# A change to a kernel

A Trainium2 kernel in raw Bass. Each change is traced through the code before it is run; then its result is given, and at the end why.

## The inputs

From the reference program:

~~~python
D_MODEL = 1024
BATCH = 1
SEQ = 256
DEPTH = 2
D_CONV = D_MODEL // 2
D_POOL = D_MODEL // 2
CONV_K = 31
POOL_WINDOWS = (2, 4, 8, 16)
N_POOL_GROUPS = len(POOL_WINDOWS)
POOL_GROUP = D_POOL // N_POOL_GROUPS
POOL_OUT_GROUP = D_MODEL // N_POOL_GROUPS
N_BRANCHES = 2
D_IN = 2 * D_CONV + D_POOL + N_BRANCHES * D_MODEL
N_EXPERT_GROUPS = 4
EXPERTS_PER_GROUP = 8
N_EXPERTS = N_EXPERT_GROUPS * EXPERTS_PER_GROUP
TOP_K = 2
D_EXPERT = D_MODEL // 4
N_MOD = 6
EPS = 1e-6
HEAD_DIM = 64
DIFF_HEADS = 4
DIFF_VDIM = 2 * HEAD_DIM
SB_HEADS = 8
DIFF_WIDTH = DIFF_HEADS * DIFF_VDIM
SB_WIDTH = SB_HEADS * HEAD_DIM
MIX_WIDTH = DIFF_WIDTH + SB_WIDTH
DIFF_QK = DIFF_HEADS * 2 * HEAD_DIM
SB_QK = SB_HEADS * HEAD_DIM
IN_WIDTH = 2 * DIFF_QK + DIFF_WIDTH + 2 * SB_QK + SB_WIDTH
Q_BLOCK = 128
PEER_HEADS = 8
N_KEYS = 128
N_EXPERTS_2 = N_KEYS * N_KEYS
PEER_TOPK = 16
HALF_Q = 128
QUERY_DIM = 2 * HALF_Q
TOKEN_CHUNK = 128
DEEPNORM_ALPHA = (2.0 * DEPTH) ** 0.25
LN_EPS = 1e-5
def setup_inputs(seed=0):
    out = dict(first_inputs(seed))
    for name, value in second_inputs(seed + 1).items():
        if name != "x":
            out[name + "_2"] = value
    return out
def setup_inputs(seed=0):
    import zlib
    import numpy as np
    out = dict(_drawn_inputs(seed))
    spreads = {}
    factors = {'conv_b': 3.312,
     'conv_ln_g': 2.701,
     'conv_ln_b': 4.582,
     'b_conv_out': 3.813,
     'b_router_group': 4.485,
     'b_router_expert': 4.693,
     'subln_g_2': 5.442}
    for name, (base, spread) in spreads.items():
        noise = np.random.default_rng([zlib.crc32(name.encode()), seed]).standard_normal(out[name].shape)
        drawn = base * np.exp(spread * noise) if base else spread * noise
        out[name] = __import__('jax').numpy.asarray(drawn.astype(out[name].dtype))
    for name, factor in factors.items():
        out[name] = (out[name] * factor).astype(out[name].dtype)
    return out
~~~

## The kernel

This version passes the check below. Parts that the changes do not touch are left out, as marked.

~~~python
import math
from contextlib import ExitStack
import concourse.bass as bass
import numpy as np
from concourse import mybir
F32 = mybir.dt.float32
BF16 = mybir.dt.bfloat16
F32R = mybir.dt.float32r
U32 = mybir.dt.uint32
I32 = mybir.dt.int32
ALU = mybir.AluOpType
ACT = mybir.ActivationFunctionType
AX = mybir.AxisListType
P = 128
D = 1024
T = 256
L = 2
KC = D // P
TH = T // P
CK = 31
DCONV = 512
CC = DCONV // P
# ... lines 23 to 34 left out
SLOTS = 3
TILE = 2048
HALF = TILE // 2
IN_T, POOL_T, CONV_T, OUT_T = 14, 1, 2, 4
J_IN = 0
J_POOL = J_IN + IN_T
# ... lines 41 to 47 stand in the diff
J_WO = IN2_T
J_WQ = J_WO + WO_T
J_KEY = J_WQ + WQ_T
J_U = J_KEY + KEY_T
J_V = J_U + U_T
# ... lines 53 to 58 stand in the diff
assert MOE_HOME + MOE_RING + MOE_X == MOE_SLOTS
WINDOWS = 2 * T + P
BLOCKS = [((3, 0, 128),),
# ... lines 62 to 92 left out
    at, out = 0, []
# ... lines 94 to 138 left out
ADA_SLOTS = 4
# ... lines 140 to 155 left out
LB = 3
UN_POOL, UN_CONV, UN_OUT, UN_ROUT = 14, 18, 22, 26
UNITS1 = 27
UN_WO, UN_WQ, UN_SC, UN_U = 12, 16, 24, 32
# ... lines 160 to 165 left out
    at, out = 0, {}
# ... lines 167 to 176 left out
def program(nc, w_ada, wstream, w_moe, x_in, params1, params2, consts, inv_count, out):
    ctx = ExitStack()
    with ctx:
        def sb(name, shape, dt=F32):
            return ctx.enter_context(nc.sbuf_tensor(name, shape, dt))
        def sem(name):
            return ctx.enter_context(nc.semaphore(name))
# ... lines 184 to 207 left out
        REGION = nc.sbuf_usable_end // 32 * 32 - 4 * 2 * KC * T
# ... lines 209 to 215 left out
        ada_home = nc.alloc_sbuf_tensor_at("ada_home", [P, 2, TILE], F32, offset=REGION)
        x_hi, x_lo = x_parts[:, 0], x_parts[:, 1]
# ... lines 218 to 221 left out
            return t[:, a:b]
        def area(at, n):
            return arena[:, at:at + n, :]
# ... lines 225 to 231 stand in the diff
        MEAN, RSTD = area(16, 1), area(18, 1)
        GA, GB = area(24, 8), area(32, 8)
        YA, YB = area(40, 8), area(48, 8)
        MIX, TMP1 = YA, GA
        VPAD = flat(64, 5)[:, 0:CC * (T + CK - 1)].rearrange("p (c t) -> p c t", c=CC)
        UP, CV = area(69, 4), area(73, 4)
        PPAD = [flat(77 + 5 * i, 5)[:, 0:CC * (T + 16)].rearrange("p (c t) -> p c t", c=CC) for i in range(4)]
        PLD = area(97, 4)
        CVN, CVS = area(116, 4), area(120, 4)
# ... lines 241 to 298 left out
        lin = [ctx.enter_context(nc.psum_tensor(f"lin{i}", [P, 512], F32))[:, :] for i in range(LB - 1)]
# ... lines 300 to 306 left out
        slot_free = [sem(f"slot_free{i}") for i in range(SLOTS)]
# ... lines 308 to 311 left out
        half_done = sem("half_done")
        first_loaded = [sem(f"first_loaded{k}") for k in range(KC // 2)]
        ada_loaded = [sem(f"ada_loaded{i}") for i in range(ADA_SLOTS)]
        ada_free = [sem(f"ada_free{i}") for i in range(ADA_SLOTS)]
# ... lines 316 to 327 left out
        lin_free = sem("lin_free")
# ... lines 329 to 332 left out
        pooled_ready, mixed_ready = sem("pooled_ready"), sem("mixed_ready")
# ... lines 334 to 349 left out
        x_hi_ready, x_lo_ready = sem("x_hi_ready"), sem("x_lo_ready")
# ... lines 351 to 373 left out
        def ada_groups_of(l):
            first, last = ada_range(l)
# ... lines 376 to 378 left out
        def _(sp):
# ... lines 380 to 382 left out
            def ada_tile(n):
                s = n % ADA_SLOTS
                sp.wait_ge(ada_free[s], n // ADA_SLOTS + 1)
                sp.dma_start(ada_slot[s], w_ada[KC + n]).then_inc(ada_loaded[s], 16)
            def block1_tile(l, j):
                s = j % SLOTS
                turn = l * (TILES1 // SLOTS) + j // SLOTS
                sp.wait_ge(slot_free[s], turn + 1)
                sp.dma_start(slot[s][:, :], wstream[turn * SLOTS + s]).then_inc(w_loaded[s], 16)
            def stream(first, n):
                with sp.Fori(0, n) as i:
                    for s in range(SLOTS):
                        sp.wait_ge(slot_free[s], first + i + 1)
                        sp.dma_start(slot[s][:, :], wstream[(first + i) * SLOTS + s]).then_inc(w_loaded[s], 16)
            def expert_tile(l, i, at):
# ... lines 398 to 401 left out
                elif i < MOE_SLOTS and s >= MOE_HOME:
                    sp.wait_ge(slot_free[s - MOE_HOME], (l + 1) * (TILES1 // SLOTS) + 1)
                sp.dma_start(moe_slot[s], w_moe[at]).then_inc(moe_loaded[s], 16)
            for l in range(L):
                first, last = ada_range(l)
# ... lines 407 to 419 left out
                for s in range(ADA_SLOTS):
                    sp.wait_ge(ada_free[s], last // ADA_SLOTS + 1)
                sp.wait_ge(mixed_ready, l + 1)
# ... lines 423 to 430 left out
            sp.wait_ge(slot_free[0], TILES // SLOTS + 1)
# ... lines 432 to 481 left out
        def _(pe):
# ... lines 483 to 497 left out
                    last.then_inc(stat_out, 1)
            def linear(count, j, rhs, unit, base_unit, chunks=None):
# ... lines 500 to 511 stand in the diff
                pe.sem_inc(slot_free[s], 1)
            for s in range(MOE_SLOTS):
# ... lines 514 to 520 stand in the diff
            pe.wait_ge(wide_ready, 1)
            zero_row = zeros[:, 0:1].to_broadcast([P, 512])
            def keep_going(bank, n):
                for _ in range(n):
                    mm(bank, zeros[:, :], zero_row, start=True, stop=True)
# ... lines 526 to 528 left out
            def half_tile(rings, c, j0, pairs, outs, closed, x_low=None, x_first=False, x_high=None, close=None):
                pe.wait_ge(hi_ready, pairs * 2 + c + 1)
                hi, lo = w_hi[c % 2], w_lo[c % 2]
                def add(out_, w, x, start, stop):
                    a, b = (x, w) if x_first else (w, x)
                    return mm(out_, a, b, start=start, stop=stop)
                for out_, terms in outs:
                    for i, (cols_, x) in enumerate(terms):
                        if x_high is not None and i % 2 == 0:
                            pe.wait_ge(x_high[0], x_high[1] + (i // 2 + 1))
                        add(out_, hi[:, cols_], x[0], start=(closed and i == 0), stop=False)
                if x_low is not None:
                    pe.wait_ge(*x_low)
                for out_, terms in outs:
                    for cols_, x in terms:
                        last = add(out_, hi[:, cols_], x[1], start=False, stop=False)
                last.then_inc(hi_used, 1)
                if c % 2 == 0:
                    pe.wait_ge(split_ready, pairs + c // 2 + 2)
                else:
                    j = j0 + c // 2
                    pe.wait_ge(slot_free[j % SLOTS], rings + j // SLOTS + 2)
                for out_, terms in outs:
                    for i, (cols_, x) in enumerate(terms):
                        last = add(out_, lo[:, cols_], x[0], start=False, stop=(closed and i == len(terms) - 1))
                    if close is not None:
                        if out_ is outs[-1][0]:
                            last.then_inc(half_done, 1)
                        mm(out_, zeros[:, :], zero_row, start=False, stop=True).then_inc(close, 1)
                if close is None:
                    last.then_inc(half_done, 1)
            def gather_bank(k):
                return acc[:, k % 7, :] if k % 7 < 4 else lin[k % 7 - 4]
            def whole_x(k):
                return slice(k * P, (k + 1) * P), (x_hi[:, k, :], x_lo[:, k, :])
# ... lines 564 to 577 left out
            def ada_tiles(first, last):
                for n in range(first, last):
                    s, k = n % ADA_SLOTS, n % KC
                    pe.wait_ge(ada_loaded[s], (n // ADA_SLOTS + 1) * 16)
                    ada_part(n // KC + 1, k, ada_slot[s], False).then_inc(ada_free[s], 1)
                    if k == KC - 1:
                        mm(ADA_SUM[:, :], zeros[:, :], zero_row, start=False, stop=True).then_inc(ada_summed, 1)
            for k in range(KC):
                if k % 2 == 0:
                    pe.wait_ge(first_loaded[k // 2], 32)
# ... lines 588 to 593 stand in the diff
                rings = l * (TILES1 // SLOTS)
                units = l * UNITS1
# ... lines 596 to 603 stand in the diff
                    ada_tiles(at, min(at + ADA_STEP, ada_range(l)[1]))
                    if j == MEAN_AT:
                        column_sum(l * 2 + 1, CV, CC)
                    elif j == VAR_AT:
                        column_sum(l * 2 + 2, SQ, CC)
                pe.wait_ge(pooled_ready, l + 1)
                w = loaded(rings, J_POOL)
                for g in range(CC):
                    pe.wait_ge(lin_free, units + UN_POOL + g + 1)
                    bank = lin[(UN_POOL + g) % LB]
# ... lines 614 to 616 left out
                    last.then_inc(slot_free[J_POOL % SLOTS] if g == CC - 1 else part_done, 1)
                pe.wait_ge(cvs_ready, l + 1)
                for j in range(CONV_T):
                    w = loaded(rings, J_CONV + j)[:, :].rearrange("p (k n) -> p k n", k=CC)
                    for half in range(2):
                        u = UN_CONV + 2 * j + half
                        pe.wait_ge(lin_free, units + u + 1)
                        for n in range(2):
                            for k in range(CC):
                                m = (2 * half + n) * P
# ... lines 627 to 635 stand in the diff
                keep_going(acc[:, 0, :], 13)
                pe.wait_ge(lin_free, units + UN_ROUT + 1)
                rw = par(par1, COL1, "router_w").rearrange("p (k n) -> p k n", k=KC)
                logits, no_rows = lin[UN_ROUT % LB][:, 0:TH * NR], zeros[:, 0:1].to_broadcast([P, TH * NR])
                mm(logits, zeros[:, :], no_rows, start=True, stop=False)
                for k in range(KC):
                    pe.wait_ge(h_ready, l * 2 * KC + (KC + k + 1))
                    for th in range(TH):
                        mm(logits[:, th * NR:(th + 1) * NR], H[:, k, th * P:(th + 1) * P], rw[:, k, :],
# ... lines 645 to 663 left out
                pe.wait_ge(lin_free, units + UNITS1 + LB)
# ... lines 665 to 687 left out
                def gate_up(p):
                    pe.wait_ge(act_ready, l * MOE_BLOCKS + p)
                    final = len(BLOCKS[p]) - 1
# ... lines 691 to 712 left out
                def down(p, read=None):
                    pe.wait_ge(act_t_ready, l * MOE_BLOCKS + p + 1)
                    pe.wait_ge(y_lo_ready, l * Y_PARTS + p)
                    final = len(BLOCKS[p]) - 1
# ... lines 717 to 755 left out
            norm_sum(2 * L, range(KC))
            keep_going(acc[:, 0, :], 13)
            with pe.Fori(0, L) as l:
# ... lines 759 to 772 stand in the diff
                        if v >= 1:
                            pe.wait_ge(lin_free, units + (QK_T + v + LB))
                        mm(bank[:, :], zeros[:, :], zero_row, start=True, stop=False)
                    outs = [(bank[:, th * T:(th + 1) * T],
                             [(slice(k * T, (k + 1) * T),
                               [x_parts[:, q, 4 * a + k, th * P:(th + 1) * P] for q in range(2)])
                              for k in range(KC // 2)]) for th in range(TH)]
                    half_tile(rings, 2 * (QK_T + v) + a, 0, pairs, outs, False, x_first=True)
                    if a == 1:
                        mm(bank[:, :], zeros[:, :], zero_row, start=False, stop=True).then_inc(values_done, 1)
                pe.wait_ge(alpha_made, 1)
                for j in range(QK_T):
                    pe.wait_ge(lin_free, units + j + 1)
# ... lines 786 to 797 left out
                def sb_scores(hh):
                    if hh >= 2:
                        pe.wait_ge(zs_ready, l * SH + hh - 1)
                    bank, r, c = sb_bank[hh % 2], sb_rows(hh), hh // 2
                    mm(bank[:, 0:T], SKT[r, c, 0:P], SQT[r, c, :], start=True, stop=True)
                    mm(bank[:, T:SW], SKT[r, c, P:T], SQT[r, c, P:T], start=True, stop=True).then_inc(z_done, 1)
                def sb_sums(hh):
# ... lines 805 to 807 left out
                    bank = sb_bank[hh % 2]
                    mm(bank[:, 0:T], later[:, :], LS[:, hh, 0:T], start=True, stop=False)
                    mm(bank[:, P:T], ones[:, :], LS[:, hh, T:SW], start=False, stop=True)
                    mm(bank[:, T:SW], later[:, :], LS[:, hh, T:SW], start=True, stop=True).then_inc(sums_done, 1)
# ... lines 812 to 821 left out
                pe.wait_ge(lin_free, units + QK_T + LB)
# ... lines 823 to 842 left out
                pe.wait_ge(lin_free, units + IN2_T + LB)
# ... lines 844 to 891 left out
                for t in range(J_WQ, J_WQ + WQ_T):
                    pe.wait_ge(lin_free, units + t + 1)
                    split_linear(t, l * 2 + 1 if t == J_WQ else None)
                pe.wait_ge(lin_free, units + UN_SC + LB)
                w = loaded(rings, J_KEY)[:, :].rearrange("p (s n) -> p s n", s=HP)
                for s in range(8):
                    th, q = divmod(s, 4)
                    pe.wait_ge(lin_free, units + UN_SC + s + 1)
# ... lines 900 to 903 left out
                    last.then_inc(slot_free[J_KEY % SLOTS] if s == 7 else part_done, 1)
# ... lines 905 to 908 left out
                with pe.Fori(0, HEAD) as i:
                    for s in range(SLOTS):
                        pe.wait_ge(lin_free, units + i * SLOTS + (UN_U + s + 1))
# ... lines 912 to 928 left out
                for c in range(C_TAIL, 2 * U_T):
                    if c % 2 == 0:
                        pe.wait_ge(lin_free, units + (UN_U + c // 2 + 1))
# ... lines 932 to 949 left out
        def _(act):
            A = nc.scalar.activation
            def gather_bank(k):
# ... lines 953 to 959 stand in the diff
                act.wait_ge(hi_used, number + c + 1)
# ... lines 961 to 967 stand in the diff
                    if final is not None:
                        act.wait_ge(gated, final)
                    last = A(act_hi[c % 2].unsqueeze(1), arena[:, bass.ds(arena_col, 1), :], ACT.Copy)
                last.then_inc(hi_ready, 1)
            def halves_done(number):
                act.wait_ge(half_done, number + 2)
            def unit1(l, u):
# ... lines 975 to 980 stand in the diff
                    tile_through(l * (TILES1 // SLOTS), J_POOL)
                elif u < UN_OUT:
                    tile_through(l * (TILES1 // SLOTS), J_CONV + (u - UN_CONV) // 2)
                else:
                    tile_through(l * (TILES1 // SLOTS), J_OUT + u - UN_OUT)
                return lin[u % LB]
            def unit2(l, u):
                count = l * (TILES2 // SLOTS) + L * (TILES1 // SLOTS)
# ... lines 989 to 995 stand in the diff
            def root(value, n):
                act.wait_ge(stat_out, value)
# ... lines 998 to 1011 left out
            act.sem_inc(lin_free, LB)
            act.wait_ge(small_loaded, 16)
            A(c_act[:, :], par(cst, COLC, "c"), ACT.Silu).then_inc(c_ready, 1)
            def ada_rows_out(group):
                act.wait_ge(ada_summed, group + 1)
                act.wait_ge(ada_turned, group)
                A(ADA_ROWS, ADA_SUM, ACT.Copy).then_inc(ada_rows, 1)
            def ada_mods_out(group):
                act.wait_ge(ada_turned, group + 1)
                A(mods[:, group * ADA_COLS:(group + 1) * ADA_COLS].rearrange("p (g c) -> p g c", g=4),
                  ADA_TURNED.rearrange("p (c g r) -> p g c r", c=4, g=4)[:, :, :, 0], ACT.Copy).then_inc(mods_ready, 1)
# ... lines 1023 to 1025 left out
            root(1, D)
            ada_rows_out(0)
            ada_mods_out(0)
# ... lines 1029 to 1038 stand in the diff
                        ada_mods_out(at // KC)
                    if (at + ADA_STEP) % KC == 0 and at + ADA_STEP <= ada_range(l)[1]:
                        ada_rows_out((at + ADA_STEP) // KC)
                    if j == VAR_AT:
# ... lines 1043 to 1049 left out
                for j in range(4):
                    bank = unit1(l, UN_POOL + j)
                    for n in range(2):
                        last = A(YB[:, 2 * j + n], bank[:, n * T:(n + 1) * T], ACT.Identity,
                                 scale=ps[:, 2 * j + n:2 * j + n + 1])
                    last.then_inc(lin_free, 1)
                bo = par(par1, COL1, "b_out")
                for j in range(4):
                    bank = unit1(l, UN_CONV + j)
                    for n in range(2):
# ... lines 1060 to 1067 stand in the diff
                    square(2 * j + 1)
                root(l * 4 + 4, D)
                modulated(1, l * 2 * KC + KC, l * 2 + 2)
                for i, b in enumerate((0, 2, 1, 3)):
                    act.wait_ge(tok_turned, l * 2 + i // 2 + 1)
                    A(XTOK[0][:, b * 512:(b + 1) * 512], acc[:, b, :], ACT.Copy).then_inc(tok_hi, 1)
                act.wait_ge(rl_ready, l + 1)
                A(RT[:, 200:210], RT[:, 200:210], ACT.Exp).then_inc(re_ready, 1)
                for k in range(KC):
                    act.wait_ge(gathered, l * KC + k + 1)
                    A(XS[:, k, 0:2 * T], gather_bank(k), ACT.Copy).then_inc(gather_out, 1)
                act.wait_ge(attr_done, l + 1)
                A(XA[:, 0:2 * T], stat[0:AT_N, :], ACT.Copy).then_inc(attr_out, 1)
# ... lines 1081 to 1094 left out
                for p in range(MOE_BLOCKS):
# ... lines 1096 to 1101 left out
                    act.wait_ge(y_done, l * Y_PARTS + p)
                    act.wait_ge(spread_ready, l * MOE_BLOCKS + p)
                    A(BACK, TURNED[:, 0:2 * P + 4], ACT.Copy).then_inc(act_t_ready, 1)
# ... lines 1105 to 1116 stand in the diff
                if k % 2 == 1:
                    last.then_inc(x_hi_ready, 1)
            for k in range(KC):
                A(xT[:, k, :], H[:, k], ACT.Copy).then_inc(x_chunks, 1)
# ... lines 1121 to 1127 stand in the diff
                    which, half = divmod(j, 2)
                    A((DQ, DK, SQT, SKT)[which][:, 2 * half:2 * half + 2],
                      unit2(l, j)[:, :].rearrange("p (c t) -> p c t", c=2), ACT.Copy).then_inc(lin_free, 1)
                def values_out(v):
                    act.wait_ge(values_done, l * len(VALUE_TILES) + (v + 1))
                    which, half = divmod(v, 2)
                    A((DV, SV)[which][:, :, half * T:(half + 1) * T],
                      lin[1][:, :].rearrange("p (c t) -> p c t", c=2), ACT.Copy).then_inc(lin_free, 1)
                act.wait_ge(lam_in, l + 1)
                A(lamb[:, 2:4], lamb[:, 0:2], ACT.Exp).then_inc(lam_exp, 1)
                def ln_normalized(n, name_g, name_b):
# ... lines 1139 to 1145 left out
                    for k in range(KC):
# ... lines 1147 to 1151 left out
                        elif n == 0:
                            last.then_inc(lin_free, 1)
# ... lines 1154 to 1161 left out
                def move(d):
                    b, h = divmod(d, DH)
                    act.wait_ge(tr_done, l * 8 + d + 1)
                    A(ATT_T[:, h, 0:b + 1, b * P:(b + 1) * P],
                      lin[0][:, 0:(b + 1) * P].rearrange("p (k q) -> p k q", k=b + 1),
                      ACT.Copy).then_inc(tr_out, 1)
# ... lines 1168 to 1206 left out
                for w4 in range(2):
                    act.wait_ge(spv_done, l * 2 + w4 + 1)
                    A(x_hi[:, 4 + 2 * w4:6 + 2 * w4], sb_bank[w4][:, :].rearrange("p (c t) -> p c t", c=2),
                      ACT.Copy).then_inc(spv_hi, 1)
# ... lines 1211 to 1213 left out
                for j in range(WQ_T):
                    if j < WQ_T - 1:
                        high_part(rings, 2 * (J_WQ + j) + 2, 0, pairs)
                        high_part(rings, 2 * (J_WQ + j) + 3, 0, pairs)
                    else:
                        high_part(rings, 0, J_U, pairs + LIN2_T)
                    A(QT[:, 2 * j:2 * j + 2], unit2(l, UN_WQ + j)[:, :].rearrange("p (c t) -> p c t", c=2),
                      ACT.Copy).then_inc(lin_free, 1)
                for s in range(8):
                    th, q = divmod(s, 4)
# ... lines 1224 to 1230 stand in the diff
                      lin[(UN_U + j) % LB][:, :].rearrange("p (c t) -> p c t", c=2), ACT.Gelu).then_inc(lin_free, 1)
                def u_steps(i):
                    for s in range(SLOTS):
                        high_part(rings + i, 2 * s + 1, J_U, pairs + i * 3)
                        high_part(rings + i, 2 * s + 2, J_U, pairs + i * 3)
# ... lines 1236 to 1248 left out
                A(gatesT, acc[:, 3, 0:T], ACT.Copy).then_inc(ptr_out, 1)
                def gelu_parts(t):
                    done = tokens_gated(t)
                    bank = lin[(UN_U + t) % LB][:, :].rearrange("p (c t) -> p c t", c=2)
# ... lines 1253 to 1284 left out
        def _(dve):
            V = nc.vector
            TT, TS, STT = V.tensor_tensor, V.tensor_scalar, V.scalar_tensor_tensor
# ... lines 1288 to 1296 left out
            def squares(src, dst):
                for c in halves_of(dst):
                    TT(dst[:, c], src[:, c], src[:, c], ALU.mult).then_inc(stat_in, 1)
            def scaled():
                for k in range(KC):
                    TT(H[:, k], xT[:, k], RSTD[:, 0], ALU.mult).then_inc(scaled_x, 1)
            def low_part(c, j, number, arena_col=None):
                dve.wait_ge(hi_ready, number + c + 1)
                if arena_col is not None:
                    TT(act_lo[c % 2].unsqueeze(1), arena[:, bass.ds(arena_col, 1), :], act_hi[c % 2].bitcast(F32).unsqueeze(1),
                       ALU.subtract).then_inc(act_lo_ready, 1)
                dve.wait_ge(half_done, number + c + 1)
                TT(w_lo[c % 2][:, :], slot[j % SLOTS][:, (c % 2) * HALF:(c % 2 + 1) * HALF], w_hi[c % 2][:, :].bitcast(F32),
                   ALU.subtract).then_inc(slot_free[j % SLOTS] if c % 2 else split_ready, 1)
# ... lines 1311 to 1318 left out
            for l in range(L):
                units = l * UNITS1
                def moved(u):
                    dve.wait_ge(lin_free, units + u + 1 + LB)
                rstd(l * 3 + 1)
                scaled()
                def modulation(layer, a, b, q, name, groups):
                    bias = par(par1, COL1, "b_ada")
                    dve.wait_ge(mods_ready, groups)
                    TT(mod[:, a:b], mods[:, layer * 6 * KC + a:layer * 6 * KC + b], bias[:, a:b], ALU.add)
                    dve.drain()
                    s = (3 * q + 1) * KC
                    STT(gain[:, q * KC:(q + 1) * KC], mod[:, s:s + KC], 1.0, par(par1, COL1, name), ALU.add, ALU.mult)
                    dve.drain().then_inc(mod_made, 1)
                if l == 0:
# ... lines 1334 to 1344 stand in the diff
                    moved(2 * half + 1)
                    TT(VPAD[:, cs, CK - 1:], UA[:, cs], SG[:, cs], ALU.mult)
                    dve.drain()
                    for c in both:
# ... lines 1349 to 1364 stand in the diff
                dve.drain()
                for s in range(4):
                    w = 1 << s
                    src = PPAD[s]
                    c = slice(s, CC)
# ... lines 1370 to 1406 stand in the diff
                    n = int(np.prod(shape))
                    v = RT[:, a:a + n]
# ... lines 1409 to 1430 left out
                TT(lge, logits[:, :, NG:NR], rb[:, :, NG:NR], ALU.add).then_inc(lin_free, 1)
# ... lines 1432 to 1469 left out
                TT(flats[2], flats[0], flats[1], ALU.add).then_inc(onehot_ready, 1)
# ... lines 1471 to 1481 left out
                place, number = RT2[:, 644:676], RT2[:, 676:708]
# ... lines 1483 to 1577 left out
                def y_low(p):
                    dve.wait_ge(y_hi_ready, l * Y_PARTS + p + 1)
                    if p < MOE_BLOCKS - 1:
                        STT(Y_LO[:, :], duo[:, :, :].rearrange("p b n -> p (b n)"), slot_w[:, p % 2:p % 2 + 1],
                            Y_HI[:, :].bitcast(F32), ALU.mult, ALU.subtract).then_inc(y_lo_ready, 1)
                    else:
                        for n in range(2):
                            c = slice(n * 512, (n + 1) * 512)
                            dve.wait_ge(y_hi_ready, l * Y_PARTS + p + 1 + n)
                            STT(Y_LO[:, c], duo[:, n, :], slot_w[:, p % 2:p % 2 + 1], Y_HI[:, c].bitcast(F32),
                                ALU.mult, ALU.subtract).then_inc(y_lo_ready, 1)
# ... lines 1589 to 1607 left out
                else:
                    TS(ALPHA_I, ident[:, :], ALPHA, None, ALU.mult)
                    TT(later[:, :], later[:, :], ident[:, :], ALU.add)
                    V.memset(EPS_COL, EPS2)
                    dve.drain().then_inc(alpha_made, 1)
                for n in range(KC):
                    if n % 2 == 0:
                        dve.wait_ge(moe_done, l * 4 + n // 2 + 1)
# ... lines 1616 to 1629 stand in the diff
            def ln_statistics(done, root_value):
                for b in range(4):
# ... lines 1632 to 1637 left out
                TS(LN_STD, LN_MV[:, :, 1], EPS2, None, ALU.add).then_inc(var_ready, 1)
# ... lines 1639 to 1643 left out
                for b in range(2):
                    TS(ZN[:, 0, b * 512:(b + 1) * 512], acc[:, b, :], LN_SCALE[:, 0:1], LN_SHIFT[:, 0:1],
                       ALU.mult, ALU.add).then_inc(near_ready, 1)
            def ln_split(done):
# ... lines 1648 to 1650 left out
                for j in range(4):
                    c = slice(2 * j, 2 * j + 2)
                    dve.wait_ge(x_chunks, done + (KC + j + 1))
                    V.tensor_copy(x_hi[:, c, :], xT[:, c, :]).then_inc(x_hi_ready, 1)
# ... lines 1655 to 1658 left out
            with dve.Fori(0, L) as l:
                units = l * UNITS2 + BASE2
                stat0 = l * 4 + (L * 4 + 1)
# ... lines 1662 to 1668 stand in the diff
                lq = par(par2, COL2, "lam_q")
                TT(LAM_PRODUCTS, lq, par(par2, COL2, "lam_k"), ALU.mult)
                dve.drain()
                V.tensor_reduce(lamb[:, 0:2], LAM_PRODUCTS.rearrange("p (q n) -> p q n", q=2), AX.X, ALU.add)\
                    .then_inc(lam_in, 1)
                dve.wait_ge(lam_exp, l + 1)
                TT(lamb[:, 4:5], lamb[:, 3:4], lamb[:, 2:3], ALU.subtract)
# ... lines 1676 to 1692 left out
                def combined(d):
# ... lines 1694 to 1704 left out
                    STT(ATT[d % 2][:, 0, 0:kv], EXO[d % 2][:, 1, 0:kv], rsm[:, a + 3:a + 4],
                        EXO[d % 2][:, 0, 0:kv], ALU.mult, ALU.add).then_inc(att_ready, 1)
                def sb_scaled(hh):
                    dve.wait_ge(z_done, l * SH + hh + 1)
                    STT(ZS[:, hh], sb_bank[hh % 2][:, 0:SW], HD ** -0.5, MASKED, ALU.mult, ALU.add).then_inc(zs_ready, 1)
                def sb_softplus(q):
                    pair = slice(2 * q, 2 * q + 2)
                    dve.wait_ge(l1_ready, l * (SH // 2) + (q + 1))
                    STT(LS[:, pair], ZS[:, pair], 0.0, LS[:, pair], ALU.max, ALU.add).then_inc(sp_ready, 1)
                def sb_exponents(q):
                    for hh in (2 * q, 2 * q + 1):
                        dve.wait_ge(sums_done, l * SH + hh + 1)
                        TT(WW[:, hh], ZS[:, hh], sb_bank[hh % 2][:, 0:SW], ALU.subtract).then_inc(wl_ready, 1)
# ... lines 1718 to 1738 left out
                V.tensor_copy(x_hi[:, 0:4, :], MIXT[:, 0:4]).then_inc(mixt_hi, 1)
                dve.drain()
                TT(x_lo[:, 0:4, :], MIXT[:, 0:4], x_hi[:, 0:4, :].bitcast(F32), ALU.subtract).then_inc(mixt_split, 1)
                for w4 in range(2):
                    dve.wait_ge(spv_hi, l * 2 + w4 + 1)
                    c = slice(4 + 2 * w4, 6 + 2 * w4)
                    last = TT(x_lo[:, c, :], sb_bank[w4][:, :].rearrange("p (c t) -> p c t", c=2),
                              x_hi[:, c, :].bitcast(F32), ALU.subtract)
                last.then_inc(mixt_split, 1)
                for c in range(2 * J_WO + 1, 2 * J_WQ + 2):
                    low_part(c, c // 2, number)
                ln_statistics(l * 8, root0 + 1)
# ... lines 1751 to 1757 stand in the diff
                        if s % step == step - 1:
                            yield
                    dve.drain()
# ... lines 1761 to 1848 left out
                def gated_columns(t):
# ... lines 1850 to 1852 left out
                    if done > 0:
                        a = arena[:, 2 * t:2 * t + 2, 0:done]
                        bank = lin[(UN_U + t) % LB][:, :].rearrange("p (c t) -> p c t", c=2)
                        TT(a, a, bank[:, :, 0:done], ALU.mult).then_inc(lin_free, 1)
                    else:
                        dve.sem_inc(lin_free, 1)
# ... lines 1859 to 1880 left out
                ln_split(l * 8 + 4).then_inc(x_lo_ready, 1)
                dve.drain().then_inc(layer_end2, 1)
            dve.drain().then_inc(final_ready, 1)
def kernel(**inputs):
# ... lines 1885 to 1892 left out
    def k_tiles(w, order=None):
        n = w.shape[1] // 256
        t = w.reshape(-1, P, n, 256).transpose(2, 1, 0, 3).reshape(n, P, -1)
        return t if order is None else t[order]
    stream = np.zeros((TILES, P, TILE), f32)
    at = 0
    def put(t):
        nonlocal at
        stream[at:at + t.shape[0], :, 0:t.shape[2]] = t
        at += t.shape[0]
# ... lines 1903 to 1912 stand in the diff
        put(f["w_o_2"][l].reshape(WO_T, 2, P, D).transpose(0, 2, 1, 3).reshape(WO_T, P, -1))
        put(halved(k_tiles(f["w_query_2"][l])))
        put(f["sub_keys_2"][l].transpose(3, 0, 1, 2).reshape(1, P, -1))
        u = f["expert_u_2"][l].reshape(P, U_T, 2, KC, P)
        put(u.transpose(1, 4, 2, 3, 0).reshape(U_T, P, -1))
        v = f["expert_v_2"][l].reshape(P, U_T, 2 * D)
        put(v.transpose(1, 0, 2))
# ... lines 1920 to 1956 left out
~~~

## The check

Each version is built for the chip and then run in the instruction-level simulator with its race detector on. The run must end, and the outputs must be finite and agree with the reference within bounds. A version can fail by a data race, a semaphore race, a deadlock, NaN or inf, wrong values, a read of memory that it has not written, or a refusal by the build. The simulator fills memory that was never written with NaN and refuses most reads of bytes that still belong to an earlier tile.

## Change 1, to the kernel above

~~~diff
--- before.py
+++ after.py
@@ -41,7 +41,7 @@
 J_CONV = J_POOL + POOL_T
 J_OUT = J_CONV + CONV_T
 TILES1 = J_OUT + OUT_T
-MEAN_AT, VAR_AT = 10, 12
+MEAN_AT, VAR_AT = 11, 12
 IN2_T, WO_T, WQ_T, KEY_T, U_T = 12, 4, 8, 1, NK // 2
 QK_T = 8
 VALUE_TILES = range(QK_T, IN2_T)
@@ -53,6 +53,13 @@
 TILES2 = J_V + U_T
 TILES = L * (TILES1 + TILES2)
 LIN2_T = IN2_T + WO_T + WQ_T
+THREE = (1, 3, 5, 7, 9, 11, 12, 13)
+PAIR_OF = {j: m for m, j in enumerate(THREE + tuple(range(J_OUT, J_OUT + OUT_T)))}
+PAIRS1 = len(PAIR_OF)
+PAIR_BASE2 = L * PAIRS1
+X_BASE2 = 2 * L
+LOWS_AT = {(0, 0): [(3, 0)], (0, 1): [(3, 1)], (0, 6): [(5, 0)], (0, 7): [(5, 1)], (0, 14): [(7, 0)],
+           (1, 0): [(7, 1)], (1, 5): [(9, 0)], (1, 6): [(9, 1)], (1, 12): [(11, 0)], (1, 13): [(11, 1)]}
 PAIRS2 = LIN2_T + 2 * U_T
 MOE_SLOTS = 13
 MOE_HOME, MOE_RING, MOE_X = 9, 2, 2
@@ -225,7 +232,7 @@
         def flat(at, n):
             return arena[:, at:at + n, :].rearrange("p a b -> p (a b)")
         FIRST_ADA = [flat(at, 8) for at in (24, 32, 40, 48, 64, 72, 80, 88)]
-        ada_slot = [ada_home[:, i, :] for i in range(2)] + [flat(56, 8), flat(101, 8)]
+        ada_slot = [flat(at, 8) for at in (40, 48, 56, 101)]
         ADA_ROWS = flat(109, 2)
         SQ, H = area(0, 8), area(8, 8)
         UA, SG = area(16, 4), area(20, 4)
@@ -500,12 +507,12 @@
                 w = loaded(count, j)
                 pe.wait_ge(lin_free, base_unit + unit + 1)
                 bank = lin[unit % LB]
-                wv = w[:, :].rearrange("p (k n) -> p k n", k=KC)
+                wv = w[:, :].rearrange("p (n k m) -> p n k m", n=2, k=KC)
                 for n in range(2):
                     for k in range(KC):
                         if n == 0 and chunks is not None:
                             pe.wait_ge(h_ready, chunks + k + 1)
-                        last = mm(bank[:, n * T:(n + 1) * T], wv[:, k, n * P:(n + 1) * P], rhs[:, k, :],
+                        last = mm(bank[:, n * T:(n + 1) * T], wv[:, n, k, :], rhs[:, k, :],
                                   start=(k == 0), stop=(k == KC - 1))
                 last.then_inc(slot_free[j % SLOTS], 1)
             for s in range(SLOTS):
@@ -514,7 +521,7 @@
                 pe.sem_inc(moe_free[s], 1)
             pe.sem_inc(half_done, 2)
             pe.sem_inc(hi_used, 2)
-            for s in range(ADA_SLOTS):
+            for s in range(2, ADA_SLOTS):
                 pe.sem_inc(ada_free[s], 1)
             pe.wait_ge(consts_made, 1)
             pe.wait_ge(zeros_made, 1)
@@ -588,6 +595,8 @@
                 if k == 4:
                     norm_sum(0, range(KC))
                 last = ada_part(0, k, FIRST_ADA[k], True)
+                if k in (2, 3):
+                    last.then_inc(ada_free[k - 2], 1)
             last.then_inc(ada_summed, 1)
             ada_turn(0)
             for l in range(L):
@@ -596,8 +605,19 @@
                 if l >= 1:
                     norm_sum(2 * l, range(KC))
                     keep_going(acc[:, 0, :], 13)
+                def three_pass(j, unit, event=None):
+                    pe.wait_ge(lin_free, units + unit + 1)
+                    for n in range(2):
+                        first = n == 0 and event is not None
+                        half_tile(rings, n, j, l * PAIRS1 + PAIR_OF[j],
+                                  [(lin[unit % LB][:, n * T:(n + 1) * T], [whole_x(k) for k in range(KC)])], True,
+                                  (x_lo_ready, event + 1) if first else None,
+                                  x_high=(x_hi_ready, event * (KC // 2)) if first else None)
                 for j in range(IN_T):
-                    linear(rings, J_IN + j, H, j, units, l * 2 * KC if j == 0 else None)
+                    if j in PAIR_OF:
+                        three_pass(J_IN + j, j, 2 * l if j == THREE[0] else None)
+                    else:
+                        linear(rings, J_IN + j, H, j, units, l * 2 * KC if j == 0 else None)
                     at = ada_range(l)[0] + ADA_STEP * j
                     if at % KC == 0 and j > 0 and at <= ada_range(l)[1]:
                         ada_turn(at // KC)
@@ -627,9 +647,8 @@
                                 last = mm(lin[u % LB][:, n * T:(n + 1) * T], w[:, k, m:m + P], CVS[:, k, :],
                                           start=(k == 0), stop=(k == CC - 1))
                         last.then_inc(slot_free[(J_CONV + j) % SLOTS] if half else part_done, 1)
-                pe.wait_ge(mixed_ready, l + 1)
                 for j in range(OUT_T):
-                    linear(rings, J_OUT + j, MIX, UN_OUT + j, units)
+                    three_pass(J_OUT + j, UN_OUT + j, 2 * l + 1 if j == 0 else None)
                     if j >= 1:
                         norm_sum(2 * l + 1, range(2 * j - 2, 2 * j))
                 norm_sum(2 * l + 1, range(2 * OUT_T - 2, 2 * OUT_T))
@@ -759,14 +778,14 @@
                 rings = l * (TILES2 // SLOTS) + L * (TILES1 // SLOTS)
                 units = l * UNITS2 + BASE2
                 stat0 = l * 4 + (L * 4 + 1)
-                pairs = l * PAIRS2
+                pairs = l * PAIRS2 + PAIR_BASE2
                 def split_linear(t, event=None):
                     for n in range(2):
                         first = n == 0 and event is not None
                         half_tile(rings, 2 * t + n, 0, pairs,
                                   [(lin[t % LB][:, n * T:(n + 1) * T], [whole_x(k) for k in range(KC)])], True,
-                                  (x_lo_ready, event + 1) if first else None,
-                                  x_high=(x_hi_ready, event * (KC // 2)) if first else None)
+                                  (x_lo_ready, X_BASE2 + event + 1) if first else None,
+                                  x_high=(x_hi_ready, (X_BASE2 + event) * (KC // 2)) if first else None)
                 def value_half(v, a):
                     bank = lin[1]
                     if a == 0:
@@ -953,7 +972,7 @@
                 return acc[:, k % 7, :] if k % 7 < 4 else lin[k % 7 - 4]
             def tile_through(rings, j):
                 act.wait_ge(slot_free[j % SLOTS], rings + j // SLOTS + 2)
-            def high_part(rings, c, j0, pairs, arena_col=None, final=None):
+            def high_part(rings, c, j0, pairs, arena_col=None, final=None, before=-1):
                 j = j0 + c // 2
                 number = pairs * 2
                 act.wait_ge(w_loaded[j % SLOTS], (rings + j // SLOTS + 1) * 16)
@@ -961,7 +980,8 @@
                 if c % 2 == 0:
                     act.wait_ge(split_ready, pairs + c // 2 + 1)
                 else:
-                    act.wait_ge(slot_free[(j - 1) % SLOTS], rings + (j - 1) // SLOTS + 2)
+                    j_odd = j + before
+                    act.wait_ge(slot_free[j_odd % SLOTS], rings + j_odd // SLOTS + 2)
                 last = A(w_hi[c % 2][:, :], slot[j % SLOTS][:, (c % 2) * HALF:(c % 2 + 1) * HALF], ACT.Copy)
                 if arena_col is not None:
                     act.wait_ge(half_done, number + c + 1)
@@ -975,6 +995,8 @@
                 part = {14: 1, 15: 2, 16: 3, UN_CONV: 4, UN_CONV + 2: 5, UN_ROUT: 6}
                 if u in part:
                     act.wait_ge(part_done, l * PARTS1 + part[u])
+                elif u in THREE:
+                    halves_done(2 * (l * PAIRS1 + PAIR_OF[u]) + 2)
                 elif u < UN_POOL:
                     tile_through(l * (TILES1 // SLOTS), J_IN + u)
                 elif u < UN_CONV:
@@ -989,7 +1011,7 @@
                 if UN_SC <= u < UN_SC + 7:
                     act.wait_ge(part_done, l * PARTS2 + (L * PARTS1 + u - UN_SC + 1))
                 elif u < UN_SC:
-                    halves_done(l * (2 * PAIRS2) + (2 * u + 2))
+                    halves_done(l * (2 * PAIRS2) + (2 * PAIR_BASE2 + 2 * u + 2))
                 else:
                     tile_through(count, J_KEY)
                 return lin[u % LB]
@@ -1029,10 +1051,20 @@
             for l in range(L):
                 units = l * UNITS1
                 modulated(0, l * 2 * KC, l * 2 + 1)
+                act.drain()
+                for q in range(KC // 2):
+                    A(x_hi[:, 2 * q:2 * q + 2], H[:, 2 * q:2 * q + 2], ACT.Copy).then_inc(x_hi_ready, 1)
+                def high_of(j, c):
+                    m = PAIR_OF[j]
+                    behind = [t for t in PAIR_OF if PAIR_OF[t] == m - 1]
+                    high_part(l * (TILES1 // SLOTS), c, j, l * PAIRS1 + m, before=(behind[0] if behind else -1) - j)
                 dsts = [UA[:, 0:2], SG[:, 0:2], UA[:, 2:4], SG[:, 2:4], UP[:, 0:2], UP[:, 2:4]]
                 dsts += [GA[:, 2 * q:2 * q + 2] for q in range(4)] + [GB[:, 2 * q:2 * q + 2] for q in range(4)]
                 for j, dst in enumerate(dsts):
                     func = ACT.Copy if j in (0, 2, 4, 5) else ACT.Sigmoid
+                    if j + 1 < IN_T and j + 1 in PAIR_OF:
+                        high_of(j + 1, 0)
+                        high_of(j + 1, 1)
                     A(dst, unit1(l, j)[:, :].rearrange("p (c t) -> p c t", c=2), func).then_inc(lin_free, 1)
                     at = ada_range(l)[0] + ADA_STEP * j
                     if at % KC == 0 and j > 0 and at <= ada_range(l)[1]:
@@ -1060,8 +1092,13 @@
                         last = A(YA[:, 2 * j + n], bank[:, n * T:(n + 1) * T], ACT.Identity,
                                  bias=bo[:, 2 * j + n:2 * j + n + 1])
                     last.then_inc(lin_free, 1)
+                    if j in (1, 2):
+                        high_of(J_OUT, j - 1)
                 root_table()
                 for j in range(OUT_T):
+                    if j + 1 < OUT_T:
+                        high_of(J_OUT + j + 1, 0)
+                        high_of(J_OUT + j + 1, 1)
                     act.wait_ge(x_added, l * ADDS1 + j + 1)
                     square(2 * j)
                     act.wait_ge(lin_free, units + UN_OUT + j + 1 + LB)
@@ -1105,12 +1142,12 @@
                 y_high(MOE_BLOCKS - 1)
                 root_table()
                 if l + 1 == L:
-                    high_part(L * (TILES1 // SLOTS), 0, 0, 0)
+                    high_part(L * (TILES1 // SLOTS), 0, 0, PAIR_BASE2)
                 for n in range(KC):
                     act.wait_ge(x_added, l * ADDS1 + OUT_T + n + 1)
                     square(n)
                 root(l * 4 + 5, D)
-            high_part(L * (TILES1 // SLOTS), 1, 0, 0)
+            high_part(L * (TILES1 // SLOTS), 1, 0, PAIR_BASE2)
             for k in range(KC):
                 act.wait_ge(scaled_x, L * 2 * KC + k + 1)
                 last = A(x_hi[:, k, :], H[:, k], ACT.Copy)
@@ -1121,7 +1158,7 @@
             with act.Fori(0, L) as l:
                 units = l * UNITS2 + BASE2
                 rings = l * (TILES2 // SLOTS) + L * (TILES1 // SLOTS)
-                pairs = l * PAIRS2
+                pairs = l * PAIRS2 + PAIR_BASE2
                 for j in range(QK_T):
                     high_part(rings, 2 * j + 2, 0, pairs)
                     high_part(rings, 2 * j + 3, 0, pairs)
@@ -1224,7 +1261,7 @@
                     A(SC[th][:, 4 * q:4 * q + 4, :],
                       unit2(l, UN_SC + s)[:, :].rearrange("p (a n) -> p a n", a=4),
                       ACT.Copy).then_inc(lin_free, 1)
-                pairs = l * PAIRS2 + LIN2_T
+                pairs = l * PAIRS2 + (PAIR_BASE2 + LIN2_T)
                 def gelu(j, i):
                     halves_done(pairs * 2 + i * 6 + (2 * j + 2))
                     A(arena[:, bass.ds(i * 6 + 2 * j, 2), :],
@@ -1334,11 +1371,20 @@
                     dve.wait_ge(par1_loaded, 16)
                     modulation(0, 0, 2 * KC, 0, "norm_g", 1)
                     dve.drain().then_inc(layer_end1, 1)
+                for q in range(KC // 2):
+                    dve.wait_ge(x_hi_ready, 2 * l * (KC // 2) + q + 1)
+                    last = TT(x_lo[:, 2 * q:2 * q + 2], H[:, 2 * q:2 * q + 2], x_hi[:, 2 * q:2 * q + 2].bitcast(F32),
+                              ALU.subtract)
+                last.then_inc(x_lo_ready, 1)
+                def low_of(j, c):
+                    low_part(c, j, 2 * (l * PAIRS1 + PAIR_OF[j]))
+                low_of(1, 0)
+                low_of(1, 1)
                 dve.wait_ge(pads_made, l + 1)
                 cw = par(par1, COL1, "conv_w").rearrange("p (c k) -> p c k", c=CC)
                 cb = par(par1, COL1, "conv_b")
                 def tap(dst, c, k):
-                    STT(dst[:, c, :], VPAD[:, c, bass.ds(k, T)], cw[:, c, bass.ds(k, 1)], dst[:, c, :], ALU.mult, ALU.add)
+                    STT(dst[:, c, :], VPAD[:, c, k:k + T], cw[:, c, k:k + 1], dst[:, c, :], ALU.mult, ALU.add)
                 for half in range(2):
                     both = (2 * half, 2 * half + 1)
                     cs = slice(2 * half, 2 * half + 2)
@@ -1349,16 +1395,19 @@
                         TS(CV[:, c, :], VPAD[:, c, 0:T], cw[:, c, 0:1], cb[:, c:c + 1], ALU.mult, ALU.add)
                         TS(CVN[:, c, :], VPAD[:, c, 1:1 + T], cw[:, c, 1:2], None, ALU.mult)
                     dve.drain()
-                    with dve.Fori(0, (CK - 3) // 4) as k4:
-                        for k in (2, 4):
-                            for c in both:
-                                tap(CV, c, k4 * 4 + k)
-                                tap(CVN, c, k4 * 4 + (k + 1))
-                            dve.drain()
+                    for g in range((CK - 3) // 2):
+                        for c in both:
+                            tap(CV, c, 2 * g + 2)
+                            tap(CVN, c, 2 * g + 3)
+                        for tile in LOWS_AT.get((half, g), []):
+                            low_of(*tile)
+                        dve.drain()
                     for c in both:
                         tap(CV, c, CK - 1)
                     dve.drain()
                     TT(CV[:, cs], CV[:, cs], CVN[:, cs], ALU.add)
+                    for tile in LOWS_AT.get((half, (CK - 3) // 2), []):
+                        low_of(*tile)
                 dve.drain().then_inc(stat_in, 2)
                 moved(5)
                 V.tensor_copy(PPAD[0][:, :, 16:], UP)
@@ -1370,37 +1419,52 @@
                     dst = PPAD[s + 1][:, c, 16:] if s < 3 else PLD[:, c, :]
                     TT(dst, src[:, c, 16:], src[:, c, 16 - w:16 + T - w], ALU.add)
                     dve.drain()
+                low_of(12, 0)
                 dve.wait_ge(inv_loaded, 16)
                 for s in range(3):
                     TT(PLD[:, s, :], PPAD[s + 1][:, s, 16:], invc[:, s, :], ALU.mult)
                 TT(PLD[:, 3, :], PLD[:, 3, :], invc[:, 3, :], ALU.mult)
                 dve.drain()
                 TT(PLD, PLD, UP, ALU.subtract).then_inc(pooled_ready, 1)
+                low_of(12, 1)
                 dve.wait_ge(stat_out, l * 4 + 2)
                 TS(MEAN[:, 0, :], stat[:, 0:T], 1.0 / DCONV, None, ALU.mult)
                 dve.drain()
                 TT(CVN, CV, over(MEAN, CC), ALU.subtract)
                 dve.drain()
                 squares(CVN, SQ[:, 0:CC, :])
+                low_of(13, 0)
+                low_of(13, 1)
                 rstd(l * 3 + 2)
                 TT(CVN, CVN, over(RSTD, CC), ALU.mult).then_inc(cvn_ready, 1)
                 modulation(l, 2 * KC, 6 * KC, 1, "ffn_g", ADA_GROUPS * (l + 1))
+                moved(UN_POOL + 3)
                 for u in range(4):
                     c = slice(2 * u, 2 * u + 2)
-                    if u == 0:
-                        moved(UN_POOL + 3)
                     TT(YB[:, c], YB[:, c], GB[:, c], ALU.mult)
+                for u in range(4):
+                    c = slice(2 * u, 2 * u + 2)
                     moved(UN_CONV + u)
                     TT(YA[:, c], YA[:, c], GA[:, c], ALU.mult)
                     dve.drain()
+                    TT(x_hi[:, c], YA[:, c], YB[:, c], ALU.add).then_inc(x_hi_ready, 1)
                     TT(MIX[:, c], YA[:, c], YB[:, c], ALU.add)
+                    dve.drain()
+                    last = TT(x_lo[:, c], MIX[:, c], x_hi[:, c].bitcast(F32), ALU.subtract)
+                    if u in (1, 2):
+                        low_of(J_OUT, u - 1)
+                last.then_inc(x_lo_ready, 1)
                 dve.drain().then_inc(mixed_ready, 1)
                 for j in range(OUT_T):
-                    dve.wait_ge(slot_free[(J_OUT + j) % SLOTS], l * (TILES1 // SLOTS) + (J_OUT + j) // SLOTS + 2)
+                    if j + 1 < OUT_T:
+                        low_of(J_OUT + j + 1, 0)
+                    dve.wait_ge(half_done, 2 * (l * PAIRS1 + PAIR_OF[J_OUT + j]) + 4)
                     for n, done in enumerate((x_added, lin_free)):
                         k = 2 * j + n
                         STT(xT[:, k], lin[(UN_OUT + j) % LB][:, n * T:(n + 1) * T], mod[:, 2 * KC + k:2 * KC + k + 1],
                             xT[:, k], ALU.mult, ALU.add).then_inc(done, 1)
+                    if j + 1 < OUT_T:
+                        low_of(J_OUT + j + 1, 1)
                 rstd(l * 3 + 3)
                 scaled()
                 def r(a, *shape):
@@ -1616,14 +1680,14 @@
                     STT(xT[:, n], accT[:, n, :], mod[:, 5 * KC + n:5 * KC + n + 1], xT[:, n],
                         ALU.mult, ALU.add).then_inc(x_added, 1)
                 if l + 1 == L:
-                    low_part(0, 0, 0)
+                    low_part(0, 0, 2 * PAIR_BASE2)
                 dve.drain().then_inc(layer_end1, 1)
             rstd(L * 3 + 1)
             fg = par(cst, COLC, "final_g")
             for k in range(KC):
                 STT(H[:, k], xT[:, k], fg[:, k:k + 1], RSTD[:, 0], ALU.mult, ALU.mult).then_inc(scaled_x, 1)
             for k in range(KC):
-                dve.wait_ge(x_hi_ready, k // 2 + 1)
+                dve.wait_ge(x_hi_ready, X_BASE2 * (KC // 2) + k // 2 + 1)
                 last = TT(x_lo[:, k, :], H[:, k], x_hi[:, k, :].bitcast(F32), ALU.subtract)
             last.then_inc(x_lo_ready, 1)
             dve.drain().then_inc(layer_end2, 1)
@@ -1662,7 +1726,7 @@
                 root0 = l * 2 + (L * 3 + 1)
                 def moved2(u):
                     dve.wait_ge(lin_free, units + u + 1 + LB)
-                number = l * (2 * PAIRS2)
+                number = l * (2 * PAIRS2) + 2 * PAIR_BASE2
                 for c in range(1, 2 * QK_T + 1):
                     low_part(c, c // 2, number)
                 dve.wait_ge(par2_loaded, l * 16 + 16)
@@ -1751,7 +1815,7 @@
                 ln_split(l * 8).then_inc(x_lo_ready, 1)
                 for c in range(2 * J_WQ + 2, 2 * LIN2_T):
                     low_part(c, c // 2, number)
-                number = l * (2 * PAIRS2) + 2 * LIN2_T
+                number = l * (2 * PAIRS2) + (2 * PAIR_BASE2 + 2 * LIN2_T)
                 def top16(vals, work, n, step, topv, topi):
                     for s in range(n):
                         V.max(topv[:, s, 0:8], vals[:, s, :])
@@ -1903,10 +1967,10 @@
     def halved(t):
         return t.reshape(-1, P, KC, 2, P).transpose(0, 1, 3, 2, 4).reshape(-1, P, TILE)
     for l in range(L):
-        put(k_tiles(f["w_in"][l], [0, 2, 1, 3] + list(range(4, 14))))
+        put(halved(k_tiles(f["w_in"][l], [0, 2, 1, 3] + list(range(4, 14)))))
         put(f["pool_w"][l].transpose(1, 0, 2).reshape(1, P, -1))
         put(f["w_conv_out"][l].reshape(CC, P, 2, 512).transpose(2, 1, 0, 3).reshape(2, P, -1))
-        put(k_tiles(f["w_out"][l]))
+        put(halved(k_tiles(f["w_out"][l])))
     for l in range(L):
         t = k_tiles(f["w_in_2"][l])
         put(np.stack([halved(t[j])[0] for j in (0, 1, 2, 3, 6, 7, 8, 9)] + [t[j] for j in (4, 5, 10, 11)]))
~~~

### Trace

1. Hunks in order.
- Constants: MEAN_AT 10→11; new THREE, PAIR_OF, PAIRS1, PAIR_BASE2, X_BASE2, LOWS_AT.
- ada_slot 0 and 1 leave ada_home (REGION) for arena 40–47 and 48–55.
- `linear` reads the weight tile as (n k m).
- Initial ada_free increments only for slots 2 and 3; slots 0 and 1 get theirs from `ada_part` at k = 2, 3.
- PE: `three_pass` for eight input tiles and four output tiles; the mixed_ready wait goes.
- Block 2 bases shift by PAIR_BASE2 and X_BASE2 on PE, ACT and DVE.
- ACT: `before` in high_part, x_hi copies, high_of calls, unit1 waits on half_done.
- DVE: x_lo, low_of calls, unrolled taps, x_hi and x_lo of the mix, out wait on half_done.
- Host: w_in and w_out tiles pass through `halved`.

2. Numbers. J_POOL=14, J_CONV=15, J_OUT=17, TILES1=21, 7 turns per slot. PAIR_OF maps 1,3,5,7,9,11,12,13 to 0..7 and 17..20 to 8..11. PAIRS1=12, PAIR_BASE2=24. X_BASE2=4, two events per layer over two layers.

3. Is the layout consistent? `k_tiles` gives per partition (k, 256); `halved` turns that into (2, k, 128). `wv[:, n, k, :]` matches, and half n is columns n*1024 onward, which high_part copies and `whole_x(k)` slices at k*128. Pool and conv tiles keep their old packing and their old views. Consistent.

4. Ada slots. Slots 0 and 1 are the bytes of FIRST_ADA[2] and [3]. May a DMA overwrite them before PE reads them? `ada_tile(0)` waits ada_free[0] ≥ 1, given by the matmul of k=2, and slot 1 by k=3. Later turns count the same as before. They also overlay YA and YB. ACT writes YB only after part_done of the pool tile, which PE issues after all input iterations and their ada_tiles; matmuls complete in order, so the reads are over. Layer 1's first loads are gated by SP lines left out (407 to 419), so their order after layer 0's users of 40–55 cannot be read here.

5. Pair semaphores, first trip (l=0, tile 1, m=0). ACT: hi_used ≥ 1 and split_ready ≥ 1 are the initial counts. For c=1, `behind` is empty, so j_odd=-1, slot 2, value 0-1+2=1, initial. DVE low_part waits hi_ready 1, 2 and half_done 1, 2 (initial 2). PE waits hi_ready 1, split_ready 2, then slot_free[1] ≥ 2, given by the odd low part. All met.
For l=1, m=0: j_odd=-1, slot_free[2] ≥ 8; tile 20 (turn 6) brings it to 8. This guards w_hi[1] against its last DVE read.

6. Middle trip: tile 7, m=3. ACT does it at j=6: hi_used ≥ 7 means halves up to index 4 (tile 5, half 0); c=1 waits slot_free[2] ≥ 3, tile 5's odd low. DVE gives tile 5 at (0,6) and (0,7). DVE low (7,0) falls at (0,14), reached by the get after the loop since g ends at 13; (7,1) at (1,0) needs half_done ≥ 8, tile 5 complete. `moved(3)` before half 1 needs only tile 3, whose lows are at (0,0), (0,1). No cycle.

7. Could the tail 11, 12, 13 block? Tile 11's lows are at (1,12), (1,13), before `stat_in` is raised by 2. PE does tile 11, its ada tiles, then the mean sum at MEAN_AT=11, and all inputs exist. Low 12 both halves follow on DVE before stat_out is awaited: half_done 13 and 14 need tile 11's halves, which need only low 11. PE sums the variance after tile 12, needing squares, which DVE issues after the low 12 parts and the mean. Low 13 comes after squares: ACT's high 13 precedes unit 12 and needs low (12,1) and tile 12's first passes. ACT's root wait at VAR_AT comes later. The chain runs forward.

8. Does SP stall because slot_free now comes from DVE? PE itself waits that slot_free before finishing tile j, so it is never later than the former increment on tile j's last matmul. SP order cannot newly deadlock.

9. Output tiles. ACT makes high (17,0) and (17,1) after conv units 1 and 2; DVE lows come at u=1 and 2, and each `moved` needs an ACT drain already issued earlier. At out j=0, ACT high (18,0) needs hi_used 19, tile 17's first half, which needs x_hi and x_lo, complete after u=3. DVE low (18,0) waits half_done 19; then the wait is 2*8+4=20, both halves of tile 17. Last: m=11 gives 26 in layer 0, equal to 2+24. norm_sum at j=1 needs squares of chunks 0 and 1, issued by ACT after high 18 only. No cycle.

10. The x operands. x_hi_ready: ACT adds 4, DVE adds 4 per layer; PE waits event*4 + 1..4; block 2 starts from 16 and DVE waits 16 + k//2 + 1. x_lo_ready reaches 4 before block 2, matching X_BASE2. ACT drains before copying H it wrote. The mix overwrites x_hi after `moved(UN_POOL + 3)`, behind tile 13 on PE. YB*GB and YA*GA are behind a drain before the sums, and MIX and x_hi behind another before x_lo. The high copies and subtractions write the F32R operands, as in block 2.

11. Removed mixed_ready wait on PE: PE no longer reads MIX; it reads x_hi and x_lo with their own waits. SP still waits mixed_ready before the expert loads. Do those loads reach REGION, where PE now reads x during the output tiles? MOE_X gives two slots, the size of REGION, but their address and first wait (lines 398 to 401) are left out. An open exposure, not a shown fault.

12. PSUM: the two halves share a bank, and the second `start` clears bits only after the first group is complete. ACT reads after half_done of both halves, DVE likewise. lin_free still guards reuse. Moving the mean sum by one step keeps it after the ada tiles of j=11; the stat and ada bank placement is left out.

13. Taps: g=0..13 gives CV 2..28 and CVN 3..29, then CV 30; the same set as before, with a drain per group. Low parts touch only slots, w_hi and w_lo.

14. Block 2: high_part 0 waits split_ready 25 and hi_used 49, the counts after 24 pairs. DVE number 48 agrees, as does unit2's half_done at 48+2u+2 plus 2.

15. Weighing: every printed counter closes. The riskiest new access is PE reading x_hi and x_lo in block 1's output tiles; their production is closed by `last.then_inc(x_lo_ready, 1)` and the x_hi_ready waits. A data race there would be the first failure. The forecast is a pass.

Verdict before the run: it passes the check (chance of passing: 70 in 100).

### Result

The version passed the check. It also gave the right result on a Trainium2 chip.

## Why change 1 passed

A near version deadlocked:

~~~text
DeadlockException: Deadlock detected!
simulate(): machine quiescent with 56 timeline(s) still parked — deadlock:
  core 0 I-13010: parked on SemWait { wait: SyncWait { sync_type: semaphore, id: 110, ant_name: Some("half_done"), wait_mode: sem_ge_imm, wait_value: Some(20), wait_reg: None }, receive_overhead_ns: 8 }
  core 0 I-154: parked on SemWait { wait: SyncWait { sync_type: semaphore, id: 104, ant_name: Some("slot_free1"), wait_mode: sem_ge_imm, wait_value: Some(7), wait_reg: None }, receive_overhead_ns: 0 }
[cut]
~~~

From that version to this one:

~~~diff
--- before.py
+++ after.py
@@ -996,5 +996,5 @@
                 if u in part:
                     act.wait_ge(part_done, l * PARTS1 + part[u])
-                elif u in PAIR_OF:
+                elif u in THREE:
                     halves_done(2 * (l * PAIRS1 + PAIR_OF[u]) + 2)
                 elif u < UN_POOL:
~~~

`PAIR_OF` is keyed by tile number: `THREE` plus tiles 17, 18, 19 and 20. `unit1` receives a unit number, and units 17 and 19 are the last pool unit and a conv unit. The two numberings agree only for the input tiles. `elif u in THREE:` keeps to those, so unit 17 goes to `tile_through(..., J_POOL)` and unit 19 to the conv tile.

With `u in PAIR_OF`, unit 17 (absent from `part`) gives `halves_done(2 * (0 + 8) + 2)`. That waits for `half_done` ≥ 20, both halves of output tile 17: 2 initial plus 18. ACT issues `high_of(J_OUT, j - 1)` only after conv units 1 and 2, so it waits for work that it has yet to feed.

The message names `half_done` with value 20. Unit 19 would ask for 24. The parked `slot_free1` ≥ 7 is likely SP's load of tile 19 (turn 6), which waits for conv tile 16. That tile's first unit, 20, needs `lin_free` ≥ 21, so unit 17 must be drained first.

The rule comes from the code: a wait must not need an increment that depends on a later instruction of the same queue. The message shows the outcome. This version also gave the right result on the chip.

The trace in hindsight. The forecast was right. Steps 5 to 9 carried it by tracing the pair counters in queue order, but no step tested `unit1` for pool and conv units, where the near version broke. Step 12 says only that "ACT reads after half_done of both halves", without asking which units take that branch.

Step 14 is false in "hi_used 49, the counts after 24 pairs": after 24 pairs `hi_used` is 2 + 48 = 50. The wait for 49 asks for one half less; 25 for `split_ready` fits.

Steps 4, 11 and 12 left doubts on left-out lines (SP's ada loads, the expert slots near REGION, bank placement). The passing run with the race detector showed no fault there.

To carry over. When a dictionary keyed by tile number selects a semaphore wait for a unit number, list every unit that reaches the test and check that the two numberings coincide there. Then check that the awaited count needs nothing issued later on the waiting engine's own queue.
